# A change to a kernel

A Trainium2 kernel in Tile. Each change is traced through the code before it is run; then its result is given, and at the end why.

## The reference

~~~python
import numpy as np
def setup_inputs():
    m, k, n = 4096, 4096, 4096
    return {
        "a": np.random.randn(m, k).astype(np.float32),
        "b": np.random.randn(k, n).astype(np.float32),
        "bias": np.random.randn(n).astype(np.float32),
    }
def reference(a: np.ndarray, b: np.ndarray, bias: np.ndarray) -> np.ndarray:
    return np.tanh(np.matmul(a, b) + bias)
import numpy as _np_drawn
_drawn = setup_inputs
def setup_inputs():
    _np_drawn.random.seed(43460892)
    return _drawn()
~~~

## The kernel

This version passes the check below.

~~~python
from contextlib import ExitStack
import concourse.bass as bass
import concourse.tile as tile
from concourse import bass_utils, mybir
from concourse._compat import with_exitstack
from concourse.bass import ds, ts
P = 128
Q = 4
QP = 32
NB = 512
fp32 = mybir.dt.float32
fp16 = mybir.dt.float16
@with_exitstack
def kernel_body(
    ctx: ExitStack,
    tc: tile.TileContext,
    a: bass.AP,
    b: bass.AP,
    bias: bass.AP,
    out: bass.AP,
):
    nc = tc.nc
    M, K = a.shape
    K2, N = b.shape
    assert (M, K, K2, N) == (4096, 4096, 4096, 4096)
    KQ = K // Q
    KT = K // P
    MT = M // P
    NCW = 1024
    NC = N // NCW
    J = NCW // NB
    TB = 4
    G = 4
    KS = 8
    AN = 3
    WARM = 24
    singles = ctx.enter_context(tc.tile_pool(name="singles", bufs=1))
    bpool = ctx.enter_context(tc.tile_pool(name="bpool", bufs=2))
    anat = ctx.enter_context(tc.tile_pool(name="anat", bufs=AN))
    atp = ctx.enter_context(tc.tile_pool(name="atp", bufs=4))
    biasp = ctx.enter_context(tc.tile_pool(name="biasp", bufs=2))
    opool = ctx.enter_context(tc.tile_pool(name="opool", bufs=4))
    psum = ctx.enter_context(tc.tile_pool(name="psum", bufs=8, space=bass.MemoryType.PSUM))
    zeros = singles.tile([P, 2 * NB], fp16, name="zeros")
    nc.vector.memset(zeros, 0.0)
    warm_a = psum.tile([P, NB], fp32, name="ps")
    warm_b = psum.tile([P, NB], fp32, name="ps")
    def mm_held(ps, rhs):
        nc.tensor.add_instruction(
            mybir.InstMatmult(
                name=nc.get_next_instruction_name(),
                start_tensor_calc=True,
                stop_tensor_calc=True,
                tile_size=(P, P),
                tile_position=(0, 0),
                ldweights=False,
                ins=[
                    nc.tensor.lower_ap(rhs, opt=False),
                    nc.tensor.lower_ap(zeros[:, :P], opt=False, for_matmul_weights=True),
                ],
                outs=[nc.tensor.lower_ap(ps)],
            )
        )
    with tc.tile_critical():
        nc.tensor.ldweights(zeros[:, :P])
        for i in range(WARM):
            mm_held(warm_a if i % 2 else warm_b, zeros[:, :NB])
    ctx.enter_context(tc.manual_schedule())
    def new_b():
        return [
            bpool.tile([P, TB, NCW], fp16, name=f"b_{i}", tag=f"b_{i}") for i in range(KT // TB)
        ]
    def load_b(bt, n0, t0, nt, q):
        src = b[ds(q * KQ + t0 * QP, nt * QP), ds(n0, NCW)]
        nc.gpsimd.dma_start(
            out=bt[t0 // TB][ds(q * QP, QP), ds(t0 % TB, nt), :],
            in_=src.rearrange("(t p) n -> p t n", p=QP),
        )
    def load_a(m0, nmb, t0, nt):
        an = anat.tile([P, nmb, nt * QP], fp16, name="an")
        for q in range(Q):
            src = a[ds(m0, nmb * QP), ds(q * KQ + t0 * QP, nt * QP)]
            nc.gpsimd.dma_start(
                out=an[ds(q * QP, QP), :, :],
                in_=src.rearrange("(mb p) k -> p mb k", p=QP),
            )
        return an
    def transpose_a(at, an, mb0, t0, nt):
        nc.vector.transpose(
            at[:, ds(t0, nt), :].rearrange("P t (mb p) -> P mb t p", p=QP),
            an[:, ds(mb0, Q), :].rearrange("P mb (t k) -> P mb t k", k=QP),
        )
    def load_bias(bias_bc, n0):
        src = bias[ds(n0, NCW)]
        nc.gpsimd.dma_start(
            out=bias_bc,
            in_=bass.AP(tensor=src.tensor, offset=src.offset, ap=[[0, P], *src.ap]),
        )
    queue, live, staged = [], [0], {}
    def pump():
        while queue and (queue[0][0] is None or live[0] < AN):
            key, uses, load = queue.pop(0)
            made = load()
            if key is not None:
                live[0] += 1
                staged[key] = [made, uses]
    def want_a(key, uses, *where):
        queue.append((key, uses, lambda: load_a(*where)))
    def want(load):
        queue.append((None, 0, load))
    def turn(at, key, mb0, t0, nt):
        pump()
        transpose_a(at, staged[key][0], mb0, t0, nt)
        staged[key][1] -= 1
        if not staged[key][1]:
            live[0] -= 1
            pump()
    def mm(ps, at, bt, t, j, start, stop):
        nc.tensor.matmul(
            ps, at[:, t, :], bt[t // TB][:, t % TB, ts(j, NB)], start=start, stop=stop
        )
    def finish(ps, addend, mi, c0, w=NB, o_sb=None, pieces=1):
        if o_sb is None:
            o_sb = opool.tile([P, w], fp32, name="o_sb")
        w //= pieces
        for i in range(pieces):
            piece = ds(i * w, w)
            nc.vector.tensor_tensor(
                out=o_sb[:, piece], in0=ps[:, piece], in1=addend[:, piece], op=mybir.AluOpType.add
            )
            nc.scalar.activation(
                o_sb[:, piece], o_sb[:, piece], mybir.ActivationFunctionType.Tanh
            )
            nc.sync.dma_start(out=out[ds(mi * P, P), ds(c0 + i * w, w)], in_=o_sb[:, piece])
    b_cur = new_b()
    spill = [
        bpool.tile([P, 4, NB], fp32, name=f"spill_{i}", tag=f"b_{i}") for i in range(2 * G * J // 4)
    ]
    ats = [atp.tile([P, KT, P], fp16, name="at") for m in range(G)] + [
        bpool.tile([P, KT, P], fp16, name=f"atx_{m}", tag=f"b_{4 + m}") for m in range(G)
    ]
    def aside(m, j):
        return spill[(m * J + j) // 4][:, (m * J + j) % 4, :]
    def put_aside(ps, m, j):
        nc.vector.tensor_tensor(
            out=aside(m, j), in0=ps, in1=bias_bc[:, ts(j, NB)], op=mybir.AluOpType.add
        )
    def end(ps, m, j):
        finish(ps, aside(m, j), m, j * NB, o_sb=aside(m, j))
    def banks():
        return [[psum.tile([P, NB], fp32, name="ps") for j in range(J)] for m in range(G)]
    def load_b_all(t0, nt):
        for q in range(Q):
            load_b(b_cur, 0, t0, nt, q)
    def across(ps, ms, t0, nt, first):
        for t in range(t0, t0 + nt):
            for m in ms:
                for j in range(J):
                    mm(ps[m][j], ats[m], b_cur, t, j, t == first, False)
    def down(ps, t0, t1, done):
        for m in range(G):
            for j in range(J):
                for t in range(t0, t1):
                    mm(ps[m][j], ats[m], b_cur, t, j, False, t == t1 - 1)
                done(ps[m][j], m, j)
    def group1(t0, t1, done, before):
        for m in range(G, 2 * G):
            for j in range(J):
                ps = psum.tile([P, NB], fp32, name="ps")
                for t in range(t0, t1):
                    mm(ps, ats[m], b_cur, t, j, t == t0, t == t1 - 1)
                before(m, j)
                done(ps, m, j)
    TA = 8
    want_a("g0a", 2, 0, 2 * Q, 0, KS)
    want(lambda: load_b_all(0, 2))
    want_a("g0b", 2, 2 * P, 2 * Q, 0, KS)
    for t in range(2, KS, 2):
        want(lambda t=t: load_b_all(t, 2))
    bias_bc = biasp.tile([P, NCW], fp32, name="bias_bc")
    want(lambda: load_bias(bias_bc, 0))
    want_a("g1a", 2, 4 * P, 2 * Q, 0, KS)
    want_a("g1b", 2, 6 * P, 2 * Q, 0, KS)
    for t in range(KS, KT, TA):
        want_a(("g0", t), G, 0, G * Q, t, TA)
        for u in range(t, t + TA, TB):
            want(lambda u=u: load_b_all(u, TB))
    for m in range(G):
        want_a(("g1", m), 1, (G + m) * P, Q, KS, KT - KS)
    todo = [(c, mi) for c in range(NC) for mi in range(MT) if (c, mi) >= (0, 2 * G)]
    ps = banks()
    turn(ats[0], "g0a", 0, 0, KS)
    turn(ats[1], "g0a", Q, 0, KS)
    across(ps, (0, 1), 0, 2, 0)
    turn(ats[2], "g0b", 0, 0, KS)
    turn(ats[3], "g0b", Q, 0, KS)
    across(ps, (2, 3), 0, 2, 0)
    across(ps, range(G), 2, KS - 4, 0)
    def turn1(m):
        turn(ats[G + m], "g1a" if m < 2 else "g1b", (m % 2) * Q, 0, KS)
    def aside0(ps, m, j):
        put_aside(ps, m, j)
        if (m, j) == (1, 1):
            turn1(0)
    down(ps, KS - 2, KS, aside0)
    turn1(1)
    def turn0(t, m):
        turn(ats[m], ("g0", t), m * Q, t, TA)
    def before1(m, j):
        if m < 6 and j == 0:
            turn1(m - 2)
        if m == 6:
            turn0(KS, j)
        if m == 7:
            turn0(KS, 2 + j)
    group1(0, KS, put_aside, before1)
    ps = banks()
    for t in range(KS, KT, TA):
        if t > KS:
            for m in range(G):
                turn0(t, m)
        across(ps, range(G), t, TA - TB if t + TA == KT else TA, KS)
    def turn2(m):
        turn(ats[G + m], ("g1", m), 0, KS, KT - KS)
    def end0(ps, m, j):
        end(ps, m, j)
        if (m, j) == (1, 1):
            turn2(0)
    down(ps, KT - TB, KT, end0)
    ahead = 3
    at_q = []
    def want_row(i):
        want_a(i, 1, todo[i][1] * P, Q, 0, KT)
    def new_at(i):
        at = atp.tile([P, KT, P], fp16, name="at")
        turn(at, i, 0, 0, KT)
        at_q.append(at)
    for i in range(ahead):
        want_row(i)
    def before2(m, j):
        if j == 0 and m < 2 * G - 1:
            turn2(m + 1 - G)
        elif m == 2 * G - 1:
            new_at(j)
    group1(KS, KT, end, before2)
    bias_next = None
    for i, (c, mi) in enumerate(todo):
        if mi == 0:
            b_cur, bias_bc = b_next, bias_next
        if c + 1 < NC and mi == (2 * G if c == 0 else 0):
            b_next = new_b()
            left = [(s, q) for s in range(KT // TB) for q in range(Q)]
        if i + ahead < len(todo):
            want_row(i + ahead)
        for s, q in left[:2]:
            want(lambda s=s, q=q, c=c, bt=b_next: load_b(bt, (c + 1) * NCW, s * TB, TB, q))
        left = left[2:]
        if c + 1 < NC and mi == MT - 4:
            bias_next = biasp.tile([P, NCW], fp32, name="bias_bc")
            want(lambda c=c, bb=bias_next: load_bias(bb, (c + 1) * NCW))
        pump()
        if i + 2 < len(todo):
            new_at(i + 2)
        at = at_q.pop(0)
        for j in range(J):
            halves = 2 if i == len(todo) - 1 and j == J - 1 else 1
            w = NB // halves
            for h in range(halves):
                ps = psum.tile([P, w], fp32, name="ps")
                c0 = j * NB + h * w
                for t in range(KT):
                    nc.tensor.matmul(
                        ps,
                        at[:, t, :],
                        b_cur[t // TB][:, t % TB, ds(c0, w)],
                        start=t == 0,
                        stop=t == KT - 1,
                    )
                finish(ps, bias_bc[:, ds(c0, w)], mi, c * NCW + c0, w, pieces=halves)
_INS = ['a', 'b', 'bias']
_OUTS = [((4096, 4096), 'float32')]
def kernel(**inputs):
    import numpy as _np
    import concourse.bacc as _bacc
    import concourse.tile as _tile
    from concourse import mybir as _mybir
    from concourse.bass_utils import run_bass_kernel_spmd as _run
    nc = _bacc.Bacc("TRN2", target_bir_lowering=False, num_devices=1)
    arrays, args = {}, []
    for name in _INS:
        a = _np.ascontiguousarray(inputs[name])
        if a.dtype.kind in "iu":
            a = a.astype(_np.int64)
        arrays[f"in_{name}_dram"] = a
        args.append(nc.dram_tensor(f"in_{name}_dram", a.shape, _mybir.dt.from_np(a.dtype), kind="ExternalInput").ap())
    for i, (shape, dtype) in enumerate(_OUTS):
        dt = _mybir.dt.from_np(_np.dtype(dtype))
        args.append(nc.dram_tensor(f"out_{i}_dram", shape, dt, kind="ExternalOutput").ap())
    with _tile.TileContext(nc) as tc:
        kernel_body(tc, *args)
    r = _run(nc, [arrays], core_ids=[0])
    got = tuple(r.results[0][f"out_{i}_dram"] for i in range(len(_OUTS)))
    return got[0]
~~~

## The check

Each version is built for the chip and then run in the instruction-level simulator with its race detector on. The run must end, and the outputs must be finite and agree with the reference within bounds. A version can fail by a data race, a semaphore race, a deadlock, NaN or inf, wrong values, a read of memory that it has not written, or a refusal by the build. The simulator fills memory that was never written with NaN and refuses most reads of bytes that still belong to an earlier tile. Tile gives a tile its slot at its first write; tiles of one tag take their slots in the order in which the code first writes them, while other ready work may be reordered; a deadlock over slots is found when the kernel is built.

## Change 1, to the kernel above

~~~diff
--- before.py
+++ after.py
@@ -40,11 +40,13 @@
     atp = ctx.enter_context(tc.tile_pool(name="atp", bufs=4))
     biasp = ctx.enter_context(tc.tile_pool(name="biasp", bufs=2))
     opool = ctx.enter_context(tc.tile_pool(name="opool", bufs=4))
-    psum = ctx.enter_context(tc.tile_pool(name="psum", bufs=8, space=bass.MemoryType.PSUM))
+    warm_pool = ctx.enter_context(tc.tile_pool(name='wp', bufs=1, space=bass.MemoryType.PSUM))
+    psum = ctx.enter_context(tc.tile_pool(name="psum", bufs=6, space=bass.MemoryType.PSUM))
     zeros = singles.tile([P, 2 * NB], fp16, name="zeros")
     nc.vector.memset(zeros, 0.0)
     warm_a = psum.tile([P, NB], fp32, name="ps")
     warm_b = psum.tile([P, NB], fp32, name="ps")
+    wide = warm_pool.tile([P, 2 * NB], fp32, name='wide')
     def mm_held(ps, rhs):
         nc.tensor.add_instruction(
             mybir.InstMatmult(
@@ -65,6 +67,8 @@
         nc.tensor.ldweights(zeros[:, :P])
         for i in range(WARM):
             mm_held(warm_a if i % 2 else warm_b, zeros[:, :NB])
+        for i in range(4):
+            mm_held(wide, zeros)
     ctx.enter_context(tc.manual_schedule())
     def new_b():
         return [
~~~

### Trace

1. The diff, in order.
 - Hunk 1a adds the pool `wp` in PSUM, `bufs=1`.
 - Hunk 1b takes pool `psum`, tag `ps`, from 8 slots to 6.
 - Hunk 1c names a tile `wide` of `[P, 2 * NB]` fp32 in `wp`.
 - Hunk 2 adds, inside the `tile_critical`, four `mm_held(wide, zeros)` with an output and a moving operand of 1024 columns.

2. PSUM space. `wide` is 1024 × 4 = 4096 bytes per partition, which is two banks of 2 KiB. Each `ps` tile is 512 × 4 = 2048 bytes, one bank, and six slots make 12288 bytes. The sum is 16384 bytes, exactly the 16 KiB per partition. Space closes with nothing left over.

3. Who writes the operands of the new instructions? `zeros` is `[P, 2 * NB]` fp16 and `nc.vector.memset(zeros, 0.0)` fills all 1024 columns before the block, so the moving read finds written bytes. The held weights are `zeros[:, :P]`, loaded by the `ldweights` above the loops. The neighbours on the TensorEngine are the 24 warm-up matmuls before and the first real matmul after, which loads its own weights. `wide` is never read, so its values reach no output.

4. Is a 1024-column matmul legal? The Trainium skill's PSUM page states that one matmul output stays within one bank, 512 fp32 columns, and that a single instruction can target only one bank on trn2. `wide` spans two. The instruction is built by hand through `mybir.InstMatmult` and `add_instruction`, not `nc.tensor.matmul`, so whether a check fires as it is added is not visible in the printed lines. A check in the back end would come after the Tile context has been left. This is a real fault whose time of detection is open.

5. Does the tag `ps` still have enough slots? First the warm-up: trip i=0 first writes `warm_b`, i=1 first writes `warm_a`, and i=23 is the last access, to `warm_a`. They hold slots 0 and 1 and have no later accessor, so both come free after the critical block.

6. The first group: `ps = banks()` makes G × J = 4 × 2 = 8 tiles of tag `ps`. `across(ps, (0, 1), 0, 2, 0)` at t=0 first writes ps[0][0], ps[0][1], ps[1][0], ps[1][1]: four slots, 2 to 5. At t=1 it accumulates into the same four. None can be released, since later code accesses all of them.

7. `across(ps, (2, 3), 0, 2, 0)` at t=0: m=2, j=0 and j=1 take the two slots that the warm-up freed. Now six of six are held. m=3, j=0 first writes ps[3][0], the seventh live tile, and needs a slot.

8. Which release could supply it? The earliest candidate is ps[0][0]. Its later accessors are the matmuls of `across(ps, range(G), 2, KS - 4, 0)`, then those of `down(ps, KS - 2, KS, aside0)`, and last the `tensor_tensor` in `put_aside`, which reads `in0=ps`. Every one of those matmuls stands after the write of ps[3][0] in the code. The other five live tiles are read out in the same `down`, also later.

9. Could reordering escape it? `ctx.enter_context(tc.manual_schedule())` stands before all of this, so the written order is kept. The Trainium skill states that MATMULs start and complete in program order. Even with free reordering, the next whole-group `across` at t=2 touches all eight tiles, but dependencies alone would not force that order; the manual schedule does. So ps[3][0] waits for the release of ps[0][0], whose release waits for matmuls queued behind ps[3][0]. The cycle holds on every run.

10. Remaining places. The second `banks()` group, `across(ps, range(G), t, ...)` at t=KS, again opens eight accumulations and would meet the same shortage at its seventh tile. `group1` and the main loop use one tile at a time and would fit in six slots. The last row, with `w` of 256 for its halves, adds no demand.

11. Weighing. Two faults stand: the two-bank matmul of step 4, and the slot cycle of steps 7 to 9. The cycle follows from printed lines alone, and a slot deadlock is found while Tile orders the kernel, ahead of back-end checks on operands. The refusal would come first only if the hand-built instruction were checked when added. The forecast is a deadlock over the slots of tag `ps`, with a refusal of the wide matmul as the alternative.

Verdict before the run: it deadlocks (chance of passing: 2 in 100).

### Result

The version deadlocked.

~~~text
DeadlockException: Deadlock detected!
Tile ps_144 (needed by I-210, InstMatmult from kernel.py::123) is waiting for a slot of tag 'ps' (without tag= or offset=, a tile's tag is its name) of pool 'psum' (bufs=6); all of that tag's slots are held by ps_138, ps_139, ps_140, ps_141, ps_142, ps_143.
Tile an_274 (needed by I-275, InstDMACopy from kernel.py::87) is waiting for a slot of tag 'an' (without tag= or offset=, a tile's tag is its name) of pool 'anat' (bufs=3); all of that tag's slots are held by an_173, an_180, an_195.
If the tiles on a line above must be live at the same time, raise bufs= for their tag or give some of them another tag.
  line 303, in kernel: with _tile.TileContext(nc) as tc:
~~~

## Trying a fix

Steps 6 to 9 found it: ps_144 is ps[3][0], ps_138 to ps_143 the six earlier tiles; the an_274 line is likely a consequence. One repair is to supply eight `ps` slots, with the pool of `wide` closed before `psum` opens. Step 4's two-bank matmul needs splitting.

~~~diff
--- before.py
+++ after.py
@@ -41,11 +41,6 @@
     biasp = ctx.enter_context(tc.tile_pool(name="biasp", bufs=2))
     opool = ctx.enter_context(tc.tile_pool(name="opool", bufs=4))
-    warm_pool = ctx.enter_context(tc.tile_pool(name='wp', bufs=1, space=bass.MemoryType.PSUM))
-    psum = ctx.enter_context(tc.tile_pool(name="psum", bufs=6, space=bass.MemoryType.PSUM))
     zeros = singles.tile([P, 2 * NB], fp16, name="zeros")
     nc.vector.memset(zeros, 0.0)
-    warm_a = psum.tile([P, NB], fp32, name="ps")
-    warm_b = psum.tile([P, NB], fp32, name="ps")
-    wide = warm_pool.tile([P, 2 * NB], fp32, name='wide')
     def mm_held(ps, rhs):
         nc.tensor.add_instruction(
@@ -64,10 +59,16 @@
             )
         )
-    with tc.tile_critical():
-        nc.tensor.ldweights(zeros[:, :P])
-        for i in range(WARM):
-            mm_held(warm_a if i % 2 else warm_b, zeros[:, :NB])
-        for i in range(4):
-            mm_held(wide, zeros)
+    with tc.tile_pool(name='wp', bufs=1, space=bass.MemoryType.PSUM) as warm_pool:
+        warm_a = warm_pool.tile([P, NB], fp32, name="warm_a")
+        warm_b = warm_pool.tile([P, NB], fp32, name="warm_b")
+        wide = warm_pool.tile([P, 2 * NB], fp32, name='wide')
+        with tc.tile_critical():
+            nc.tensor.ldweights(zeros[:, :P])
+            for i in range(WARM):
+                mm_held(warm_a if i % 2 else warm_b, zeros[:, :NB])
+            for i in range(4):
+                for j in range(2):
+                    mm_held(wide[:, ts(j, NB)], zeros[:, ts(j, NB)])
+    psum = ctx.enter_context(tc.tile_pool(name="psum", bufs=8, space=bass.MemoryType.PSUM))
     ctx.enter_context(tc.manual_schedule())
     def new_b():
~~~

Pool `wp` takes four banks and closes before `psum` opens with eight, so both `banks()` groups fit and the largest PSUM total is 16 KiB per partition. Each held matmul now writes 512 columns, one bank. The remaining risk is that the space of a closed pool is not handed to the next pool, or not ordered behind the warm-up; scoped pools make that unlikely. Chance of passing: 85 in 100.

The patched version passed the check.

The patch cures the fault: with `wp` closed before `psum` opens, eight `ps` slots exist and the check passes, though the patched version was not run on a chip. The run also shows that the closed pool's banks are handed on. It gives up the two-bank form, as each wide matmul became two of 512 columns. No run tried the wide form with eight `ps` slots, so a refusal of it stays unproven. No other place needs mending.

## Why change 1 failed

The rule comes from the message: tiles of one tag that must be live at once need that many slots, or another tag. Here that is the eight tiles of one `banks()` call, none read out before the `down` that follows. Before the change `bufs=8` covered them, and the warm-up tiles borrowed two of those same slots and were done with them.

On a chip. The build stops while the instructions are being ordered, so no program exists and nothing reaches a chip.

The trace in hindsight. Steps 7 and 8 decided it: the seventh tile needs a slot, and no release comes before `down`. Step 9 rested on a guess about what `manual_schedule` does, which is not printed; the result agrees with it.

The doubt of step 4 is partly settled: adding the 1024-column matmul raised no error before ordering stopped. Whether a later check refuses it was not run, since the patched version splits it. Step 10's shortage in the second `banks()` group was not run either.

The trace did not foresee the an_274 line. Counted in code order, its holders are `g1a`, `g1b` and `("g0", 8)`, and the waiting load is pumped only after `turn1(1)`. That transpose stands behind the `put_aside` calls that the blocked group never reaches, so the line follows from the first.

To carry over. When a change lowers the `bufs` of a tag, count the most tiles of that tag that must be live at once, each from its first write to its last use, and compare the count with the new `bufs`.
